# A change to a kernel

A Trainium2 kernel in Tile. Each change is traced through the code before it is run; then its result is given, and at the end why.

## The inputs

From the reference program:

~~~python
D_MODEL = 1024
BATCH = 1
SEQ = 256
DEPTH = 2
GRID_W = 64
CTX_LEN = 256
BLOCK_Q = 128
RET_CHUNK = 128
ROPE_THETA = 10000.0
EPS = 1e-6
RET_HEADS = 8
RET_HEAD_DIM = 64
GQA_HEADS = 8
GQA_KV_HEADS = 2
GQA_HEAD_DIM = 64
GQA_GROUP = GQA_HEADS // GQA_KV_HEADS
MLA_HEADS = 8
MLA_Q_RANK = 384
MLA_KV_RANK = 256
MLA_NOPE = 64
MLA_ROPE = 32
MLA_V = 64
FFN_DIM = 2816
N_EXPERTS = 8
TOP_K = 2
EXPERT_DIM = 3584
RET_W = RET_HEADS * RET_HEAD_DIM
GQA_QW = GQA_HEADS * GQA_HEAD_DIM
GQA_KW = GQA_KV_HEADS * GQA_HEAD_DIM
L0_WIDTHS = (RET_W, RET_W, RET_W, RET_W, GQA_QW, GQA_KW, GQA_KW)
L0_IN = sum(L0_WIDTHS)
L0_SPLITS = tuple(int(v) for v in np.cumsum(L0_WIDTHS)[:-1])
L1_WIDTHS = (MLA_Q_RANK, MLA_KV_RANK, MLA_ROPE)
L1_IN = sum(L1_WIDTHS)
L1_SPLITS = tuple(int(v) for v in np.cumsum(L1_WIDTHS)[:-1])
kernel_name = "hybrid_retention_gqa_mla_moe_dit"
~~~

The reference program's inputs, by name, type and shape:

~~~text
x: float32 [1, 256, 1024]
c: float32 [1, 1024]
ctx: float32 [1, 256, 1024]
c_ctx: float32 [1024]
l0_ada_w: float32 [1024, 6144]
l0_ada_b: float32 [6144]
l0_norm1_g: float32 [1024]
l0_norm2_g: float32 [1024]
l0_w_in: float32 [1024, 2816]
l0_ret_log_decay: float32 [2, 8]
l0_q_norm_g: float32 [64]
l0_k_norm_g: float32 [64]
l0_w_out: float32 [1024, 1024]
l0_ffn_w1: float32 [1024, 2816]
l0_ffn_w3: float32 [1024, 2816]
l0_ffn_w2: float32 [2816, 1024]
l1_ada_w: float32 [1024, 6144]
l1_ada_b: float32 [6144]
l1_norm1_g: float32 [1024]
l1_norm2_g: float32 [1024]
l1_w_in: float32 [1024, 672]
l1_q_lora_g: float32 [384]
l1_kv_lora_g: float32 [256]
l1_w_uq: float32 [384, 768]
l1_w_ukv: float32 [256, 1024]
l1_q_nope_g: float32 [64]
l1_q_rope_g: float32 [32]
l1_k_nope_g: float32 [64]
l1_k_rope_g: float32 [32]
l1_w_out: float32 [512, 1024]
l1_router: float32 [1024, 8]
l1_exp_w1: float32 [8, 1024, 3584]
l1_exp_w3: float32 [8, 1024, 3584]
l1_exp_w2: float32 [8, 3584, 1024]
~~~

## The kernel

This version passes the check below. Parts that the changes do not touch are left out, as marked.

~~~python
from contextlib import ExitStack
import concourse.bass as bass
import concourse.tile as tile
from concourse import mybir
from concourse.masks import make_identity
from concourse._compat import with_exitstack
F32 = mybir.dt.float32
F32R = mybir.dt.float32r
I32 = mybir.dt.int32
AF = mybir.ActivationFunctionType
ALU = mybir.AluOpType
AX = mybir.AxisListType
PSUM = bass.MemoryType.PSUM
P = 128
D = 1024
KD = D // P
# ... lines 17 to 40 left out
def hybrid_kernel(ctx: ExitStack, tc: tile.TileContext, i, out):
    nc = tc.nc
    ACT, DVE, PE = nc.scalar, nc.vector, nc.tensor
    const = ctx.enter_context(tc.tile_pool(name="const", bufs=1))
    res = ctx.enter_context(tc.tile_pool(name="res", bufs=1))
    small = ctx.enter_context(tc.tile_pool(name="small", bufs=2))
    modp = ctx.enter_context(tc.tile_pool(name="modp", bufs=1))
    units = ctx.enter_context(tc.tile_pool(name="units", bufs=2))
    psp = ctx.enter_context(tc.tile_pool(name="psp", bufs=1, space=PSUM))
    cnt = [0]
    def nm(s):
        cnt[0] += 1
        return f"{s}_{cnt[0]}"
    def psum(tag):
        return psp.tile([P, 512], F32, tag=tag, bufs=BANKS[tag], name=nm("ps"))
    def v3(ap, a):
        return ap.rearrange("p (a b) -> p a b", a=a)
    def mm(o, l, r, start, stop):
        PE.matmul(o, l, r, start=start, stop=stop)
    UR = (units, "uraw", 2)
    rings = {"raw": [UR] * 2, "H": [(units, "uH", 2)] * 2, "L": [(units, "uL", 2)] * 2}
# ... lines 62 to 65 left out
        return pool.tile([P, 2048], F32 if kind == "raw" else F32R, tag=tag, bufs=n, name=nm(tag))
    def load_unit(src, shape):
        n = shape[0] * shape[1]
        t = ring_tile("raw")
        nc.sync.dma_start(v3(t[:, :n], shape[0]), src)
        return t
    def split_to(H, L, src, inorder=False):
        h = ACT.copy(H, src)
        l = DVE.tensor_sub(L, src, H.bitcast(F32))
        if inorder:
            tc.keep_in_program_order(h)
            tc.keep_in_program_order(l)
    def split_unit(src, shape):
        n = shape[0] * shape[1]
        raw = load_unit(src, shape)
        H, L = ring_tile("H"), ring_tile("L")
# ... lines 82 to 85 left out
    def tok(t):
        return slice(t * P, (t + 1) * P)
# ... lines 88 to 94 left out
        ps = {t: psum(tag) for t, tag in zip(toks, tags)}
        for k0 in range(0, ktiles, kmax):
# ... lines 97 to 111 left out
        for _, f in rows_pieces(*args):
# ... lines 113 to 126 left out
        for _, _, f in sorted(todo, key=lambda x: x[:2]):
            f()
    def rstd(ms, n, scale=None):
# ... lines 130 to 137 left out
        DVE.tensor_scalar(ii, a.bitcast(I32), 1, None, op0=ALU.logical_shift_right)
        DVE.tensor_scalar(y.bitcast(I32), ii, -1.0, MAGIC, op0=ALU.mult, op1=ALU.add)
        DVE.tensor_scalar(a, a, -0.5, None, op0=ALU.mult)
        for _ in range(3):
# ... lines 142 to 175 left out
    class Ada:
# ... lines 177 to 186 left out
        def step(self, n=1):
            for _ in range(n):
                if self.k == KD:
                    return
                raw = self.load(self.k)
# ... lines 192 to 201 left out
        ps = psum("T")
# ... lines 203 to 220 left out
    def gate_rows(row, j0, s, pool, tag, bufs=1):
# ... lines 222 to 228 left out
    def add_gated(ps, g, xr, t, c0, cn, pool, tag="gtmp", bufs=2):
# ... lines 230 to 232 left out
    def norm_rows(xr, pool, junk=None, tag="xn", act=()):
        ms = small.tile([P, 2], F32, tag="ms", name=nm("ms"))
        xn = []
        if not junk:
            both = pool.tile([P, 2, D], F32, tag=tag, bufs=1, name=nm("xn"))
        for t in range(2):
            o = pool.tile([P, D], F32, tag=junk, bufs=1, name=nm("xn")) if junk else both[:, t, :]
            ACT.activation(o, xr[:, t, :], AF.Square, scale=1.0 / 32.0, accum_out=ms[:, t:t + 1])
            xn.append(xr[:, t, :] if junk else o)
        rs = rstd(ms, 2)
# ... lines 243 to 248 left out
    def mod_split(xn, s1, sh, s, pool, X, col0, hft="hf", kps=range(KD // 2)):
        for kp in kps:
# ... lines 251 to 254 left out
            hf = pool.tile([P, 2, 256], F32, tag=hft, bufs=2, name=nm("hf"))
            for kk in range(2):
# ... lines 257 to 262 left out
                else:
                    ACT.activation(hf[:, kk, :], src, AF.Identity, scale=s1[:, k, s:s + 1],
                                   bias=0.0 if sh is None else sh[:, k, s:s + 1])
            g, r = 2 * kp // X.per, 2 * kp % X.per
            split_to(X.hs[g][:, r:r + 2, col0:col0 + 256], X.ls[g][:, r:r + 2, col0:col0 + 256], hf)
    def softmax_rows(ps, nk, scale, pool, sums, col, bufs=3):
# ... lines 269 to 278 left out
    x_r = load_res("rx", i["x"])
# ... lines 280 to 300 left out
        ps = psum("T")
# ... lines 302 to 308 left out
    xp = ctx.enter_context(tc.tile_pool(name="xp", bufs=1))
    l0 = ctx.enter_context(ExitStack())
    la = l0.enter_context(tc.tile_pool(name="la", bufs=1))
    lt = l0.enter_context(tc.tile_pool(name="lt", bufs=2))
    X_TAGS = (("a0", "a2"), ("h0", "h1"))
    def x_tiles(n):
        return [xp.tile([P, 4, 512], F32R, tag=tg, name="x1" + tg) for tg in X_TAGS[n]]
    X = Split(*([t] for t in x_tiles(0)), 4)
    keep_rings = dict(rings)
    CB, H2, H3 = ((xp, t, 1) for t in ("xn", "h2", "h3"))
# ... lines 319 to 323 left out
        us = [ring_tile("raw") for _ in range(2)]
# ... lines 325 to 328 left out
        ps = psum(("ada", "o")[q % 2])
# ... lines 330 to 354 left out
        for kp in range(KD // 2):
# ... lines 356 to 373 left out
        hf = lt.tile([P, 512], F32, tag="hf", bufs=2, name=nm("hf"))
# ... lines 375 to 405 left out
    cb = xp.tile([P, 2048], F32, tag="xn", name="cb")
# ... lines 407 to 417 left out
    sg = res.tile([P, 4, 512], F32, tag="rc", name="sg")
    gq = {}
    ss = small.tile([P, 40], F32, tag="ss40", bufs=1, name="ss")
# ... lines 421 to 431 left out
    DVE.tensor_scalar(lg256, lgt, 256.0, None, op0=ALU.mult)
# ... lines 433 to 471 left out
    def gqa_scores(t, hp):
# ... lines 473 to 475 left out
        for hf in range(2):
# ... lines 477 to 481 left out
        rc = small.tile([P, 2], F32, tag="grc", bufs=3, name=nm("grc"))
# ... lines 483 to 495 left out
        for half in range(n // 2):
# ... lines 497 to 509 left out
            tmp = lt.tile([P, 512], F32, tag="hf", bufs=2, name=nm("osum"))
# ... lines 511 to 519 left out
    def rv_evac(u):
        def evac(t, ps):
# ... lines 522 to 526 left out
            vc = lt.tile([P, 4, 64], F32, tag="hf", bufs=2, name=nm("vc"))
            DVE.scalar_tensor_tensor(vc, mu.unsqueeze(2).to_broadcast([P, 4, 64]), -1.0 / 64.0, v, op0=ALU.mult, op1=ALU.add)
            hs = slice(4 * u, 4 * u + 4)
            for hf in range(2):
                h2 = slice(4 * u + hf, 4 * u + 4, 2)
                split_to(rv[t][:, h2, hf, :], rv[t][:, h2, 1 - hf, :], vc[:, hf::2, :])
        return evac
    def cols_chunks(w, c0, evacs):
        ws = []
        def chunk(b, n, st):
            if not ws:
                ws.extend(split_unit(w_src(w, 0, KD, c0, 256), (KD, 256)))
            if n == 0:
                st["ps"] = psum("mm")
            ps, (wh, wl) = st["ps"], ws
            if n < 2:
                for k in range(4 * n, 4 * n + 4):
                    mm(ps, wh[:, k, tok(b)], X.H(k, slice(0, 512)), k == 0, False)
                    mm(ps, wh[:, k, tok(b)], X.L(k, slice(0, 512)), False, False)
            else:
                for k in range(KD):
                    mm(ps, wl[:, k, tok(b)], X.H(k, slice(0, 512)), False, k == KD - 1)
                evacs[b](ps)
        out = []
        for b in range(2):
            st = {}
            out.append([(1, lambda b=b, n=n, st=st: chunk(b, n, st)) for n in range(3)])
# ... lines 554 to 570 left out
    for t in (2, 3, 0, 1):
        for hp in range(4):
            if (t, hp) == (3, 0):
                heads.append((0.1, lambda: gqa_pre(0)))
            heads.append((1 if t < 2 else 0.5, lambda t=t, hp=hp: gqa_scores(t, hp)))
            if heads[1:]:
                heads.append((2 if t < 2 else 1, gqa_attend))
# ... lines 578 to 585 left out
    for hf in range(2):
        nc.gpsimd.memset(ones2[64 * hf:64 * hf + 64, hf:hf + 1], 1.0)
    def ret_masks(hp):
        W = []
        for hf in range(2):
# ... lines 591 to 593 left out
            ACT.activation(wb[:, 0, :], band[:, 2, :], AF.Identity, scale=lgt[:, 8 + h:9 + h])
            DVE.scalar_tensor_tensor(wf[:, 0, :], band[:, 1, :], lgt[:, h:h + 1], wb[:, 0, :], op0=ALU.mult, op1=ALU.add)
            ACT.activation(wf[:, 0, :], wf[:, 0, :], AF.Exp)
            DVE.tensor_add(wf[:, 0, P:2 * P], wf[:, 0, P:2 * P], ident)
            ACT.activation(wf[:, 1, :], band[:, 0, :], AF.Exp, scale=lgt[:, h:h + 1], bias=lg256[:, h:h + 1])
            ACT.activation(wb[:, 1, :], band[:, 0, :], AF.Exp, scale=nlg[:, h:h + 1], bias=lg256[:, 8 + h:9 + h])
            DVE.tensor_add(wf[:, 1, :], wf[:, 1, :], wb[:, 1, :])
            W.append(wf)
        return W
    rs = {}
    PAIRS = {"xx": (0, 0, 0), "xc": (0, 1, 1), "cc": (1, 1, 0)}
    def ret_scores(hp, part):
        qs, ks, _ = PAIRS[part]
        sps = [psum("S"), psum("S")]
        for kt in range(2):
            for hf in range(2):
                pr = slice(64 * hf, 64 * hf + 64)
# ... lines 611 to 613 left out
        for hf in range(2):
            f = lt.tile([P, 512], F32, tag="hf", bufs=2, name=nm("stf"))
            for kt in range(2):
                c = slice(256 * kt, 256 * kt + 256)
                DVE.scalar_tensor_tensor(f[:, c], sps[hf][:, c], 0.125,
                                         rs["W", hp][hf][:, PAIRS[part][2], P * (1 - kt):P * (1 - kt) + 256],
                                         op0=ALU.mult, op1=ALU.mult)
            st = lt.tile([P, 2, 512], F32R, tag="pt", bufs=4, name=nm("st"))
            split_to(st[:, 0, :], st[:, 1, :], f)
            sts.append(st)
        rs[part] = sts
    def ret_out(hp, part):
        qs, ks, _ = PAIRS[part]
        if part == "xx":
            rs["o"] = [psum("o"), psum("T")]
        for hf in range(2):
            o = rs["o"][hf][:, 256 * qs:256 * qs + 256]
            for kt in range(2):
                v = rv[2 * ks + kt][:, 2 * hp + hf, :, :].rearrange("p a c -> p (a c)")
                for p in range(2):
                    mm(o, v, rs[part][hf][:, p, 256 * kt:256 * kt + 256], part != "xc" and kt == 0 and p == 0,
                       part != "xx" and kt == 1 and p == 1)
        if part == "cc":
            oT = rs["oT", hp] = lt.tile([P, 512], F32, tag="sq", bufs=2, name=nm("oT"))
            for hf in range(2):
                a, b = slice(64 * hf, 64 * hf + 64), slice(64 - 64 * hf, 128 - 64 * hf)
                ACT.copy(oT[a, :], rs["o"][hf][b, :])
                DVE.tensor_add(oT[a, :], rs["o"][hf][a, :], oT[a, :])
    def ret_norm(hp):
        sq = lt.tile([P, 512], F32, tag="hf", bufs=2, name=nm("osq"))
        ACT.activation(sq, rs["oT", hp], AF.Square, scale=0.125)
# ... lines 645 to 651 left out
        rs["gs"] = gs
    def ret_gate(hp):
        tp = psum("T")
        for t in TOK:
            transpose(tp[:, tok(t)], rs["gs"][:, t, :, :].rearrange("p h d -> p (h d)"))
        DVE.tensor_mul(sg[:, :, tok(hp)], v3(tp[:, :], 4), v3(rs["oT", hp][:, :], 4))
    wps, wun = {}, {}
    def wo_load(ch, g):
        raw = ring_tile("raw")
        r3 = v3(raw[:, :], 4)
# ... lines 662 to 667 left out
        H, L = ring_tile("H"), ring_tile("L")
        split_to(H, L, raw)
        wun[ch, g] = v3(H[:, :], 4), v3(L[:, :], 4)
    WO_TAGS = {(0, 0): "mm", (0, 1): "mm", (0, 2): "ada", (0, 3): "S", (1, 0): "o", (1, 1): "S", (1, 2): "mm", (1, 3): "mm"}
    def wo_mm(ch, g, t):
# ... lines 673 to 676 left out
        H, L = cg if g else cr
        ps, (wh, wl) = wps[ch, t], wun[ch, g]
# ... lines 679 to 683 left out
    def ret_steps(hp):
        steps = [lambda: ret_scores(hp, "xx")]
        if hp:
            steps.append(lambda: ret_norm(hp - 1))
        steps += [lambda: ret_scores(hp, "xc"), lambda: ret_out(hp, "xx")]
        if hp:
            steps.append(lambda: ret_gate(hp - 1))
        if hp < 3:
            steps.append(lambda: rs.update({("W", hp + 1): ret_masks(hp + 1)}))
        steps += [lambda: ret_scores(hp, "cc"), lambda: ret_out(hp, "xc"), lambda: ret_out(hp, "cc")]
        return [(1, f) for f in steps]
    rs["W", 0] = ret_masks(0)
    for _, f in proj[0]:
        f()
    ada2 = Ada(0, 2)
    for hp in range(3):
        if hp == 1:
            tc.keep_in_program_order(ACT.activation(sg, sg, AF.Silu))
# ... lines 702 to 705 left out
    x_r = load_res("rx", i["x"])
    cr = [xp.tile([P, 4, 512], F32R, tag=f"a{n}", name=f"cr{n}") for n in (0, 2)]
    def cr_split(hp):
        split_to(v3(cr[0][:, hp, :], 4), v3(cr[1][:, hp, :], 4), sg[:, :, tok(hp)])
# ... lines 710 to 718 left out
    c_r = load_res("rc", i["ctx"])
    def wo_end(ch, t):
        wo_mm(ch, 0, t)
        add_gated(wps[ch, t], g1x if t < 2 else g1c, x_r if t < 2 else c_r, t % 2, 512 * ch, 512, lt, "prob", 4)
# ... lines 723 to 729 left out
    sh2 = mod_shift(mT, 2, "sh2_0")
    mT = mod_T(row2)
    s2 = mod_scale(mT, 0, "l0_norm2_g", "s2_0")
    hT = [xp.tile([P, 4, 512], F32R, tag=f"h{n}", name=f"h2{n}") for n in range(4)]
    X2 = Split(hT[:2], hT[2:], 4)
    xn = norm_rows(x_r, xp)
    for t in (2, 3):
        wo_mm(1, 1, t)
    for t in (2, 3):
        mod_split(xn, s2, sh2, 0, lt, X2, 0, kps=(2 * t - 4, 2 * t - 3))
        wo_end(1, t)
    l0.close()
    xq = ctx.enter_context(tc.tile_pool(name="xq", bufs=1))
# ... lines 743 to 747 left out
    xn = norm_rows(c_r, xp, tag="a0")
    mod_split(xn, s2, sh2, 1, ft, X, 256)
# ... lines 750 to 752 left out
    ada = Ada(1, 0)
    XS, CS, ALL = slice(0, 256), slice(256, 512), slice(0, 512)
    A = None
    def ffn_act(p1, p3, b, cs):
# ... lines 757 to 760 left out
        split_to(A.H(b, cs), A.L(b, cs), a[:, :n])
    def ffn_pair(part, b0, cs):
        f0, nb, n = PARTS[part][0] + b0, min(2, PARTS[part][1] - b0), cs.stop - cs.start
        ws = [split_unit(w_src(i[w], 0, KD, f0 * P, nb * P), (KD, nb * P)) for w in ("l0_ffn_w1", "l0_ffn_w3")]
        for b in range(nb):
            pp = []
            for w in ws:
                ps = psum("mm")
                block_cols(ps[:, :n], *w, tok(b), X, cs)
                pp.append(ps)
            ffn_act(*pp, b0 + b, cs)
    def ffn_down(part, s):
        f0, nf = PARTS[part]
        for ch in range(2):
            for t, ps in rows_gemm(A, i["l0_ffn_w2"], nf, 512 * ch, 512, (2 * s, 2 * s + 1),
                                   ("S", "S") if ch == 0 else ("T", "T"), w0=f0).items():
                add_gated(ps, (g2x, g2c)[s], (x_r, c_r)[s], t % 2, 512 * ch, 512, ft)
    def new_A():
        aT = [xp.tile([P, 4, 512], F32R, tag=f"a{n}", name=nm(f"a{n}")) for n in range(4)]
        return Split(aT[:2], aT[2:], 4)
    for part in range(2):
        A = new_A()
        f0, nf = PARTS[part]
        for b0 in range(0, nf, 2):
# ... lines 785 to 796 left out
            ada.step()
        for ch in range(2):
            for t, ps in rows_gemm(A, i["l0_ffn_w2"], nf, 512 * ch, 512, TOK, ("S", "S", "T", "T"), w0=f0).items():
                add_gated(ps, g2x if t < 2 else g2c, x_r if t < 2 else c_r, t % 2, 512 * ch, 512, ft)
    row0 = ada.row()
# ... lines 802 to 804 left out
    def new_A1():
        t = [xp.tile([P, 8, 256], F32R, tag=f"a{n}", name=nm(f"a{n}")) for n in range(4)]
        return Split(t[0:1], t[1:2], 8), Split(t[2:3], t[3:4], 8, 256)
    Ax, Ac = new_A1()
    half = []
    def blk(n, s=1):
        b0, w = 2 * (n // 2), n % 2
        ws = split_unit(w_src(i[("l0_ffn_w1", "l0_ffn_w3")[w]], 0, KD, (PARTS[2][0] + b0) * P, 2 * P), (KD, 2 * P))
        ps = psum("mm")
        for b in range(2):
            block_cols(ps[:, 256 * b:256 * b + 256], *ws, tok(b), X, (XS, CS)[s])
        half.append(ps)
        if w:
            p1, p3 = half
            half.clear()
# ... lines 820 to 823 left out
            split_to(A.hs[0][:, b0:b0 + 2, :], A.ls[0][:, b0:b0 + 2, :], v3(a[:, :], 2))
# ... lines 825 to 832 left out
    h3x = [xq.tile([P, KD, 256], F32R, tag=f"xp{n}", name=f"h3x{n}") for n in range(2)]
# ... lines 834 to 844 left out
    mk = [xp.tile([96, 8, 256], F32, tag=f"a{2 * n}", name=f"mk{n}") if n == 0 else None for n in range(2)]
    mv = [xp.tile([P, 2, 2, 512], F32R, tag=f"a{2 * n + 1}", name=f"mv{n}") if n == 0 else None for n in range(2)]
    def lora_T(rows, n, gname, X):
        for b in range(n // P):
# ... lines 849 to 853 left out
            ACT.activation(f, tp[:, :256], AF.Identity, scale=vecT[:, g0:g0 + 1])
            split_to(X.H(b, slice(0, 256)), X.L(b, slice(0, 256)), f)
    def lora(ps, n):
        ms = small.tile([P, 2], F32, tag="ms", name=nm("lms"))
        rows = []
        for t in range(2):
            r = ft.tile([P, 384], F32, tag="lr", bufs=2, name=nm("lr"))
            ACT.activation(r[:, :n], ps[t][:, :n], AF.Square, accum_out=ms[:, t:t + 1])
            rows.append(r)
        rs = rstd(ms, 2, 1.0 / n)
        for t in range(2):
            ACT.activation(rows[t][:, :n], ps[t][:, :n], AF.Identity, scale=rs[:, t:t + 1])
# ... lines 866 to 879 left out
    def rope_keys(s):
# ... lines 881 to 885 left out
        rs = rstd(ms, 2, 1.0 / 32.0)
        DVE.tensor_mul(k, k, rs.unsqueeze(2).to_broadcast([P, 2, 32]))
# ... lines 888 to 894 left out
    def kv_mm(CK, s, tt, ws, tags):
        wh, wl = ws
        for ch in range(2):
            cs = slice(512 * ch, 512 * ch + 512)
# ... lines 899 to 901 left out
    def kv_rows(pp, s, tt, kr_, rs2=None):
# ... lines 903 to 905 left out
        for ch in range(2):
            ACT.activation(s3[:, 4 * ch:4 * ch + 4, :], v3(pp[ch][:, :], 4)[:, :, :64], AF.Square, scale=0.125)
        DVE.reduce_sum(kss, s3, axis=AX.X)
        rs = rstd(kss, 8, 1.0 if rs2 is None else rs2[1][:, tt:tt + 1])
        ACT.copy(kr_[:, :, 64:], krr[:, 2 * s + tt, :].unsqueeze(1).to_broadcast([P, 8, 32]))
        for ch in range(2):
            hs = slice(4 * ch, 4 * ch + 4)
            u, rb = v3(pp[ch][:, :], 4)[:, :, :64], rs[:, hs].unsqueeze(2).to_broadcast([P, 4, 64])
            if rs2 is None:
                DVE.tensor_mul(kr_[:, hs, :64], u, rb)
            else:
                DVE.scalar_tensor_tensor(kr_[:, hs, :64], u, rs2[0][:, tt:tt + 1], rb, op0=ALU.mult, op1=ALU.mult)
        for ch in range(2):
            u = v3(pp[ch][:, :], 4)[:, :, 64:]
            H, L = (v3(mv[s][:, p, tt, 256 * ch:256 * ch + 256], 4) for p in range(2))
            if rs2 is None:
                split_to(H, L, u)
            else:
                r = rs2[0][:, tt:tt + 1]
                ACT.activation(H, u, AF.Identity, scale=r)
                DVE.scalar_tensor_tensor(L, u, r, H.bitcast(F32), op0=ALU.mult, op1=ALU.subtract)
# ... lines 927 to 938 left out
    def q_rows(pp, t):
# ... lines 940 to 945 left out
        DVE.tensor_scalar(qss[:, :8], qss[:, :8], 0.5, None, op0=ALU.mult)
        rs = rstd(qss, 16, 1.0 / 32.0)
        qr_ = kr_tile()
        for ch in range(2):
            u = v3(pp[ch][:, :384], 4)
            hs = slice(4 * ch, 4 * ch + 4)
            DVE.tensor_mul(qr_[:, hs, :64], u[:, :, :64], rs[:, hs].unsqueeze(2).to_broadcast([P, 4, 64]))
            DVE.tensor_mul(qr_[:, hs, 64:], u[:, :, 64:],
                           rs[:, 8 + 4 * ch:12 + 4 * ch].unsqueeze(2).to_broadcast([P, 4, 32]))
# ... lines 955 to 964 left out
    def kr_tile(tag="gx", bufs=1):
        if tag == "xn":
            return v3(xp.tile([P, 2048], F32, tag=tag, name=nm("krx"))[:, :768], 8)
        return v3(fa.tile([P, D], F32, tag=tag, bufs=bufs, name=nm("krx"))[:, :768], 8)
    blk(0)
    blk(1)
    xn = norm_rows(x_r, xp)
    mod_split(xn, s1, sh1, 0, ft, X3, 0)
    shc = [small.tile([P, KD], F32R, tag=f"shc{n}", bufs=1, name=f"shc{n}") for n in range(2)]
    split_to(*shc, sh1[:, :, 1])
    SHC = SplitRow(*shc)
    blk(2)
    ps_k, ps_b = [psum("S") for _ in range(2)], psum("o")
    for k0 in (0, 4):
        ws = split_unit(w_src(w_in1, k0, 4, 384, 288), (4, 288))
        for t in range(2):
            unit_rows(ps_k[t][:, :288], X3, *ws, k0, 4, KD, tok(t))
        unit_rows(ps_b[:, :288], SHC, *ws, k0, 4, KD, tok(0))
# ... lines 983 to 988 left out
    ps_q = rows_gemm(X3, w_in1, KD, 0, 384, (0, 1), ("o", "ada"))
# ... lines 990 to 995 left out
    pk = kv_mm(CK, 0, 0, ws, ("S", "S"))
    lora_T(rows_q, 384, "l1_q_lora_g", CQ)
    k0 = kv_rows(pk, 0, 0, kr_tile())
    pk = kv_mm(CK, 0, 1, ws, ("o", "ada"))
    blk(5)
    k1 = kv_rows(pk, 0, 1, kr_tile("xn"))
    ws = [split_unit(w_src(i["l1_w_uq"], 0, 3, 384 * ch, 384), (3, 384)) for ch in range(2)]
    blk(6)
    kv_T(k0, 0, 0)
    q0 = q_rows(q_mm(0, ws, ("S", "S")), 0)
    blk(7)
    kv_T(k1, 0, 1)
    mqt = xp.tile([96, 2, 4, 256], F32, tag="xn", name="mq")
    mq = [mqt[:, n, :, :] for n in range(2)]
    pq = q_mm(1, ws, ("o", "ada"))
    f0, nf = PARTS[2]
    msc = small.tile([P, 2, 2], F32, tag="msc", bufs=1, name="msc")
    h3c = [xp.tile([P, KD, 256], F32R, tag=f"h{n}", name=f"h3c{n}") for n in range(2)]
    C3 = Split(h3c[:1], h3c[1:], KD)
    rings["raw"] = [UR] * 2 + [(xq, "xp0", 1), (xq, "xp1", 1), (xp, "h2", 1)]
    ada1 = Ada(1, 1)
    ada1.step(2)
    def c_half(ch, pss):
        for t, ps in pss.items():
            add_gated(ps, g2c, c_r, t % 2, 512 * ch, 512, ft)
        for t in range(2):
            o = ft.tile([P, 512], F32, tag="a", bufs=2, name=nm("csq"))
            ACT.activation(o, c_r[:, t, 512 * ch:512 * ch + 512], AF.Square, scale=1.0 / 32.0,
# ... lines 1024 to 1030 left out
    pc = rows_gemm(A, i["l0_ffn_w2"], nf, 512, 512, (2, 3), ("S", "S"), w0=f0)
# ... lines 1032 to 1035 left out
    ps_k = [psum("mm") for _ in range(2)]
# ... lines 1037 to 1045 left out
    rs = rstd(ms, 2)
    rows, ms = [], small.tile([P, 2], F32, tag="ms", name=nm("cms"))
    for t in range(2):
        r = ft.tile([P, 384], F32, tag="lr", bufs=2, name=nm("lr"))
        DVE.scalar_tensor_tensor(r[:, :256], ps_k[t][:, :256], rs[:, t:t + 1], cbias[:, :256], op0=ALU.mult, op1=ALU.add)
        rows.append(r)
# ... lines 1052 to 1054 left out
    for t in range(2):
        DVE.scalar_tensor_tensor(krr[:, 2 + t, :], ps_k[t][:, 256:288], rs[:, t:t + 1], cbias[:, 256:288],
                                 op0=ALU.mult, op1=ALU.add)
# ... lines 1058 to 1063 left out
    mk[1] = xp.tile([96, 8, 256], F32, tag="a2", name="mk1")
    mv[1] = xp.tile([P, 2, 2, 512], F32R, tag="a3", name="mv1")
# ... lines 1066 to 1068 left out
    pk = [kv_mm(CK, 1, tt, ws, (("S", "S"), ("mm", "mm"))[tt]) for tt in range(2)]
    ada1.step(2)
    kc = [kv_rows(pk[0], 1, 0, kr_tile(), (rs2, rs2q))]
    row1 = ada1.row()
    ada2 = Ada(1, 2, "o")
    ada2.step(2)
    kv_T(kc[0], 1, 0)
    kc.append(kv_rows(pk[1], 1, 1, kr_tile(), (rs2, rs2q)))
    ada2.step(2)
    kv_T(kc[1], 1, 1)
    fts.close()
    lt = l1.enter_context(tc.tile_pool(name="l1t", bufs=2))
    o12 = xp.tile([P, 2, 4, 256], F32R, tag="h3", name="o12")
    O = Split([o12[:, 0, :, :]], [o12[:, 1, :, :]], 4)
    xnL = res.tile([P, 2, D], F32R, tag="rc", name="xnL")
    xnH = xq.tile([P, 2, D], F32R, tag="xp0", name="xnH")
    routS = fa.tile([P, KD, NE], F32, tag="routS", name="routS")
    shR = fa.tile([P, NE], F32, tag="shR", name="shR")
    st = {}
    mqueue = []
    def mla_scores(t, h):
        if h % 2 == 0:
            st["sum", t, h // 2] = small.tile([P, 2], F32, tag="msum", name=nm("msum"))
        ps = psum("S")
        for s in range(2):
            mm(ps[:, 256 * s:256 * s + 256], mq[h // 4][:, h % 4, tok(t)], mk[s][:, h, :], True, True)
        mqueue.append(softmax_rows(ps, 512, 96.0 ** -0.5, lt, st["sum", t, h // 2], h % 2, 4))
    def mla_attend(t, hp, between):
        pr = [mqueue.pop(0) for _ in range(2)]
        rc = small.tile([P, 2], F32, tag="mrc", name=nm("mrc"))
        DVE.reciprocal(rc, st["sum", t, hp])
        rw = lt.tile([P, 2, 64], F32, tag="rw", bufs=1, name=nm("rw"))
        DVE.tensor_copy(rw, rc.unsqueeze(2).to_broadcast([P, 2, 64]))
        pts = []
        for half in range(2):
            tp = psum("T")
            for j in range(2):
                for hf in range(2):
                    transpose(tp[:, tok(2 * j + hf)], pr[hf][:, tok(2 * half + j)])
            pt = lt.tile([P, 2, 512], F32R, tag="probT", bufs=2, name=nm("probT"))
            split_to(pt[:, 0, :], pt[:, 1, :], tp)
            pts.append(pt)
            if between:
                between.pop(0)()
        o_ps = psum("o")
        mm(o_ps[:, 256:384], rw.rearrange("p a b -> p (a b)"), ident, True, True)
        for kt in range(4):
            r = slice(256 * (kt % 2), 256 * (kt % 2) + 256)
# ... lines 1117 to 1124 left out
        for hf in range(2):
            r = slice(64 * hf, 64 * hf + 64)
            DVE.tensor_mul(ov[r, :], o_ps[r, tok(hf)], rb[r, :])
        split_to(o12[:, 0, hp, tok(t)], o12[:, 1, hp, tok(t)], ov)
    wo_raw = []
    def w_out_gated(c):
        raw = load_unit(w_src(i["l1_w_out"], 0, 4, 512 * c, 512), (4, 512))
        for k in range(4):
            nc.gpsimd.tensor_mul(raw[:, 512 * k:512 * k + 512], raw[:, 512 * k:512 * k + 512], g1x[:, 512 * c:512 * c + 512])
        wo_raw.append(raw)
    def out_proj(t, hp):
        if "w" not in st:
            st["w"] = []
            for raw in wo_raw:
                H, L = ring_tile("H"), ring_tile("L")
                split_to(H, L, raw)
                st["w"].append((v3(H[:, :], 4), v3(L[:, :], 4)))
        if hp == 0:
            st["ops"] = [psum("mm") for _ in range(2)]
        for ch in range(2):
            wh, wl = st["w"][ch]
            ps = st["ops"][ch]
# ... lines 1147 to 1163 left out
    ACT.activation(zero, ident, AF.Copy, scale=0.0)
    def route(t, also=lambda n: None):
        ms = small.tile([P, 2], F32, tag="ms2", name=nm("ms2"))
        for ch in range(2):
            cs = slice(512 * ch, 512 * ch + 512)
            DVE.tensor_add(x_r[:, t, cs], x_r[:, t, cs], st["ops"][ch])
            o = fa.tile([P, 512], F32, tag="ck", name=nm("xsq"))
            ACT.activation(o, x_r[:, t, cs], AF.Square, scale=1.0 / 32.0, accum_out=ms[:, ch:ch + 1])
        also(0)
        tT = fa.tile([P, KD, P], F32, tag="cq", name="tT")
        for ch in range(2):
            tp = psum("T")
            for k in range(4):
                transpose(tp[:, tok(k)], x_r[:, t, tok(4 * ch + k)])
            ACT.copy(tT[:, 4 * ch:4 * ch + 4, :], v3(tp[:, :], 4))
        also(1)
        if t == 0:
            st["rt"] = psum("ada")
        lps = st["rt"][:, NE * t:NE * t + NE]
        for k in range(KD):
            mm(lps, tT[:, k, :], routS[:, k, :], k == 0, k == KD - 1)
        DVE.tensor_add(ms[:, 0:1], ms[:, 0:1], ms[:, 1:2])
        rs = rstd(ms[:, 0:1], 1)
        ACT.activation(xnH[:, t, :], x_r[:, t, :], AF.Identity, scale=rs)
        also(2)
        DVE.scalar_tensor_tensor(lg[:, t, :], lps, rs, shR, op0=ALU.mult, op1=ALU.add)
        gt = small.tile([P, NE, NE], F32, tag="rgt", bufs=1, name=nm("rgt"))
        eq = small.tile([P, NE, NE], F32, tag="req", bufs=1, name=nm("req"))
        lj = lg[:, t, :].unsqueeze(1).to_broadcast([P, NE, NE])
        le = lg[:, t, :].unsqueeze(2).to_broadcast([P, NE, NE])
        DVE.tensor_tensor(gt, lj, le, op=ALU.is_gt)
        DVE.tensor_tensor(eq, lj, le, op=ALU.is_equal)
        DVE.tensor_mul(eq, eq, tri)
        DVE.tensor_add(gt, gt, eq)
        DVE.reduce_sum(rank[:, t, :], gt, axis=AX.X)
        DVE.tensor_scalar(sel[:, t, :], rank[:, t, :], 1.5, None, op0=ALU.is_lt)
        st["rs", t] = rs
        pps = st["rt"][:, NE * (t + 2):NE * (t + 3)]
        tmp = const.tile([P, NE], F32, tag="rtmp", name=nm("rtmp"))
        DVE.tensor_scalar(tmp, sel[:, t, :], -4096.0, 4096.0, op0=ALU.mult, op1=ALU.add)
        also(3)
        for t_ in range(t + 1):
            mm(pps, trit[:, t - t_, :], sel[:, t_, :], t_ == 0, t_ == t)
        DVE.tensor_add(pos[:, t, :], tmp, pps)
        select(S0, 0, 0, t)
        also(4)
        if t == 0:
            xn_low(0)
    def select(S, half, e, t):
        ins = DVE.tensor_tensor(S[:, t, :, :], iota[:, half, :].unsqueeze(1).to_broadcast([P, 2, P]),
# ... lines 1214 to 1232 stand in the diff
            cs = slice(c, c + 512)
            tc.keep_in_program_order(DVE.scalar_tensor_tensor(
                xnL[:, t, cs], x_r[:, t, cs], st["rs", t], xnH[:, t, cs].bitcast(F32), op0=ALU.mult, op1=ALU.subtract))
    g1x = gate_rows(row1, 0, 0, fa, "gc")
    sh2 = mod_shift(mod_T(row1), 2, "sh2_1")
    S0 = modp.tile([P, 2, 2, P], F32R, tag="adab", name="S0")
    pairs = [(t, hp) for t in range(2) for hp in range(4)]
    ada2.step(2)
    for hf in range(2):
        mla_scores(0, hf)
    row2 = ada2.row()
    for n, (t, hp) in enumerate(pairs):
        nxt = [lambda q=q, hf=hf: mla_scores(q[0], 2 * q[1] + hf) for q in pairs[n + 1:n + 2] for hf in range(2)]
        mla_attend(t, hp, nxt)
        if n < 2:
            w_out_gated(n)
        if n == 1:
            s2 = mod_scale(mod_T(row2), 0, "l1_norm2_g", "s2_1")
            DVE.tensor_mul(routS, rout, s2[:, :, 0:1].to_broadcast([P, KD, NE]))
            lps = psum("ada")
            for k in range(KD):
                mm(lps[:, :NE], sh2[:, k, 0:1].to_broadcast([P, P]), rout[:, k, :], k == 0, k == KD - 1)
# ... lines 1255 to 1265 left out
    rings["raw"], ringpos["raw"] = [UR] * 2, 0
    first = [(load_unit(w_src(i["l1_exp_w1"][0], k0, 4, 0, 512), (4, 512)), ring_tile("H"), ring_tile("L")) for k0 in (0, 4)]
# ... lines 1268 to 1270 left out
    gathers = {1: [(0, "S")], 2: [(1, "S")], 3: [(2, "o"), (3, "mm")]}
    def fill(n):
        for kp, tag in gathers.get(n, ()):
            gather_first(kp, tag)
        for p, u, c in quarters.get(n, ()):
            raw, H, L = first[u]
            cs = slice(512 * c, 512 * c + 512)
            if p == "H":
                ins = ACT.copy(H[:, cs], raw[:, cs])
            else:
                ins = DVE.tensor_sub(L[:, cs], raw[:, cs], H[:, cs].bitcast(F32))
            tc.keep_in_program_order(ins)
    fill(-1)
    route(1, fill)
    table(AF.Silu)
    l1.close()
# ... lines 1287 to 1293 stand in the diff
    def weights():
        for m, r in ((m1, 0.0), (m2, 1.0)):
            tc.keep_in_program_order(DVE.tensor_scalar(m, rank, r, None, op0=ALU.is_equal))
        v1 = const.tile([P, 2], F32, tag="v1", name="v1")
        v2 = const.tile([P, 2], F32, tag="v2", name="v2")
        tmp = const.tile([P, 2, NE], F32, tag="rtmp", name="rtmp2")
        DVE.tensor_mul(tmp, m1, lg)
        DVE.reduce_sum(v1, tmp, axis=AX.X)
        DVE.tensor_mul(tmp, m2, lg)
        DVE.reduce_sum(v2, tmp, axis=AX.X)
# ... lines 1304 to 1307 left out
        DVE.tensor_scalar(wt1, e2, 1.0, None, op0=ALU.add)
# ... lines 1309 to 1314 left out
    def count():
        ps = psum("ada")
        for t in range(2):
            tc.keep_in_program_order(PE.matmul(ps[:, :NE], trit[:, 1, :], sel[:, t, :], start=t == 0, stop=t == 1))
        cmax = const.tile([P, 1], F32, tag="cmax", name="cmax")
        tc.keep_in_program_order(DVE.reduce_max(cmax, ps[:, :NE], axis=AX.X))
        DVE.tensor_copy(cmi, cmax)
    def moe(half):
        STs, xe, Ss = {}, {}, {}
        def gather_begin(e):
            if e == 0 and half == 0:
                Ss[e] = S0
            else:
# ... lines 1328 to 1335 stand in the diff
                for t in range(2):
                    transpose(tp[:, tok(2 * ee + t)], Ss[e][:, t, ee, :].bitcast(F32))
            for ee in range(2):
# ... lines 1339 to 1373 stand in the diff
                transpose(tp[:, tok(b)], a[:, tok(b)])
            aa = mo.tile([P, 2, 4, P], F32R, tag="aa", bufs=2, name=nm("aa"))
            split_to(aa[:, 0, :, :], aa[:, 1, :, :], v3(tp[:, :], 4))
            return aa
        def second(e, j, aa, yps, then=None):
            for u in range(2):
                if u and then:
                    then()
                r0 = (4 * j + 2 * u) * P
                wh, wl = split_unit(i["l1_exp_w2"][e, r0:r0 + 2 * P, :].rearrange("(k p) c -> p k c", p=P), (2, D))
                for ch in range(2):
                    cs = slice(512 * ch, 512 * ch + 512)
                    for k in range(2):
                        b = 2 * u + k
                        mm(yps[ch], aa[:, 0, b, :], wh[:, k, cs], j == 0 and b == 0, False)
                        mm(yps[ch], aa[:, 1, b, :], wh[:, k, cs], False, False)
                for ch in range(2):
                    cs = slice(512 * ch, 512 * ch + 512)
                    for k in range(2):
                        b = 2 * u + k
                        mm(yps[ch], aa[:, 0, b, :], wl[:, k, cs], False, j == NJ - 1 and b == 3)
        def second_last(e, j, aa, yps):
            y = mo.tile([P, 2, D], F32R, tag="y", name=nm("y"))
            for ch in range(2):
                cs = slice(512 * ch, 512 * ch + 512)
                for b0, n in ((0, 4),) if ch == 0 else ((0, 2), (2, 2)):
                    wh, wl = split_unit(w_src(i["l1_exp_w2"][e], 4 * j + b0, n, 512 * ch, 512), (n, 512))
                    for b in range(n):
                        mm(yps[ch], aa[:, 0, b0 + b, :], wh[:, b, :], False, False)
                        mm(yps[ch], aa[:, 1, b0 + b, :], wh[:, b, :], False, False)
                    for b in range(n):
                        mm(yps[ch], aa[:, 0, b0 + b, :], wl[:, b, :], False, b0 + b == 3)
                y_parts(yps, (ch,), y)
                scatter(e, y, (("o", "ada"), ("mm", "mm"))[ch], (ch,))
                for t in range(2):
                    nc.sync.dma_start(outv[:, t, cs], x_r[:, t, cs])
        def y_parts(yps, chs=(0, 1), y=None):
            if y is None:
                y = mo.tile([P, 2, D], F32R, tag="y", name=nm("y"))
            for ch in chs:
                cs = slice(512 * ch, 512 * ch + 512)
                g = mo.tile([P, 512], F32, tag="hf", name=nm("yg"))
                DVE.tensor_mul(g, yps[ch], g2[ch])
                split_to(y[:, 0, cs], y[:, 1, cs], g)
            return y
        def scatter(e, y, tags=("o",), chs=(0, 1)):
            n = 0
            for t in range(2):
                for ch in chs:
                    cs = slice(512 * ch, 512 * ch + 512)
                    ps = psum(tags[n % len(tags)])
                    n += 1
                    l = STs[e][:, tok(t)]
                    mm(ps, l, y[:, 0, cs], True, False)
                    mm(ps, l, y[:, 1, cs], False, True)
                    DVE.scalar_tensor_tensor(x_r[:, t, cs], ps, gat[:, t, e:e + 1], x_r[:, t, cs],
                                             op0=ALU.mult, op1=ALU.add)
        gather_begin(0)
# ... lines 1432 to 1439 stand in the diff
        pend, yst, yps = None, None, None
        for e in range(NE):
            for j in range(NJ):
                x_ = xe[e]
                XE = Split([x_[:, 0, :, :]], [x_[:, 1, :, :]], KD)
                pp = []
                for wi, w in enumerate((i["l1_exp_w1"], i["l1_exp_w3"])):
                    ps = psum("mm")
# ... lines 1448 to 1467 stand in the diff
                a = mo.tile([P, 512], F32, tag="a", name=nm("ma"))
                tc.keep_in_program_order(ACT.activation(a, pp[0], AF.Silu))
                DVE.tensor_mul(a, a, pp[1])
                if e == 0 and j == 0:
                    gather_S(0)
                if half == 0 and e == 0 and j == 1:
                    weights()
                    count()
                    for ch in range(2):
# ... lines 1477 to 1481 left out
                if end:
                    aa = []
                    def then():
                        aa.append(transposed(a))
                if pend is not None:
# ... lines 1487 to 1489 left out
                if j == 0:
                    yps = [psum("S"), psum("S")]
                pend = (e, j, a, yps)
        second_last(pend[0], pend[1], aa[0], pend[3])
# ... lines 1494 to 1520 left out
def kernel(**inputs):
# ... lines 1522 to 1533 left out
    out = nc.dram_tensor("out_0_dram", (1, NT, D), F32, kind="ExternalOutput").ap()
# ... lines 1535 to 1538 left out
~~~

## The check

Each version is built for the chip and then run in the instruction-level simulator with its race detector on. The run must end, and the outputs must be finite and agree with the reference within bounds. A version can fail by a data race, a semaphore race, a deadlock, NaN or inf, wrong values, a read of memory that it has not written, or a refusal by the build. The simulator fills memory that was never written with NaN and refuses most reads of bytes that still belong to an earlier tile. Tile gives a tile its slot at its first write; tiles of one tag take their slots in the order in which the code first writes them, while other ready work may be reordered; a deadlock over slots is found when the kernel is built.

## Change 1, to the kernel above

~~~diff
--- before.py
+++ after.py
@@ -1214,19 +1214,20 @@
                                 pos[:, t, e:e + 2].unsqueeze(2).to_broadcast([P, 2, P]), op=ALU.is_equal)
         if e:
             tc.keep_in_program_order(ins)
-    def gather_mm(ps, S, kp, ts):
+    def gather_mm(ps, S, es, kp, ts):
+        w = P * (es.stop - es.start)
         for kk in range(2):
-            o = ps[:, 256 * kk:256 * kk + 256]
+            o = ps[:, w * kk:w * kk + w]
             for t in ts:
                 for x_ in (xnH, xnL):
-                    mm(o, x_[:, t, tok(2 * kp + kk)], S[:, t, :, :].rearrange("p a b -> p (a b)"),
+                    mm(o, x_[:, t, tok(2 * kp + kk)], S[:, t, es, :].rearrange("p a b -> p (a b)"),
                        len(ts) == 2 and x_ is xnH and t == 0,
                        x_ is xnL and t == 1 and (kk == 1 or len(ts) == 2))
     first_ps = []
     def gather_first(kp, tag):
         ps = psum(tag)
         tc.keep_in_program_order(PE.matmul(ps, zero, zero[:, 0:1].to_broadcast([P, 512]), start=True, stop=False))
-        gather_mm(ps, S0, kp, (0,))
+        gather_mm(ps, S0, slice(0, 1), kp, (0,))
         first_ps.append(ps)
     def xn_low(t):
         for c in range(0, D, 512):
@@ -1287,7 +1288,8 @@
     mo = ctx.enter_context(tc.tile_pool(name="mo", bufs=1))
     steady = [UR] * 2 + [(xq, "xp1", 1)] + [(xp, t, 1) for t in ("h0", "h1", "h2", "a0", "a2", "xn")] + [(mo, "raw", 2)] * 2
     H3, Y = (xp, "h3", 1), (mo, "y", 1)
-    rings["raw"] = (steady + [H3, Y]) * 3 + steady + [H3] + steady * 80
+    A3 = (xp, "a3", 1)
+    rings["raw"] = (steady[:-2] + [A3] + steady[-2:] + [H3, Y]) * 2 + (steady + [H3, Y]) * 1 + steady + [H3] + steady * 80
     ringpos["raw"] = 2
     outv = rows_view(out)
     g2 = {}
@@ -1328,8 +1330,9 @@
                 Ss[e] = modp.tile([P, 2, 2, P], F32R, tag="adab", name=nm("S"))
                 for t in range(2):
                     select(Ss[e], half, e, t)
-            for ee in range(2):
-                xe[e + ee] = xp.tile([P, 2, KD, P], F32R, tag=("a1", "a3", "h3")[(e + ee) % 3], name=nm("xe"))
+        def x_rows(es):
+            for e in es:
+                xe[e] = xp.tile([P, 2, KD, P], F32R, tag=("a1", "a3", "h3")[e % 3], name=nm("xe"))
         def gather_S(e):
             tp = psum("T")
             for ee in range(2):
@@ -1339,35 +1342,28 @@
                 s = mo.tile([P, 256], F32R, tag="ST", bufs=4, name=nm("ST"))
                 ACT.copy(s, tp[:, 256 * ee:256 * ee + 256])
                 STs[e + ee] = s
-        def gather_step(e, kp, tag=None):
-            if e == 0 and half == 0:
+        def gather_step(es, kp, tag=None):
+            S, ss, w = Ss[es[0] & ~1], slice(es[0] % 2, es[0] % 2 + len(es)), P * len(es)
+            if tag and half == 0:
                 ps = first_ps[kp]
-                gather_mm(ps, Ss[e], kp, (1,))
+                gather_mm(ps, S, ss, kp, (1,))
             else:
                 ps = psum(tag or ("ada", "o")[kp % 2])
-                gather_mm(ps, Ss[e], kp, (0, 1))
-            hf = hf_tile(kp, tag)
+                gather_mm(ps, S, ss, kp, (0, 1))
+            if tag and kp % 2 == 0:
+                spare.append(mo.tile([P, 2, 2, 256], F32, tag="aa", bufs=2, name=nm("mhf")))
+            hf = spare[-1][:, kp % 2, :, :] if tag else mo.tile([P, 2, 256], F32, tag="hf", name=nm("mhf"))
             for kk in range(2):
                 k = 2 * kp + kk
-                o = ps[:, 256 * kk:256 * kk + 256]
+                o = ps[:, w * kk:w * kk + w]
                 if tag and kk:
-                    DVE.tensor_scalar(hf[:, kk, :], o, s2[:, k, 0:1], sh2[:, k, 0:1], op0=ALU.mult, op1=ALU.add)
+                    DVE.tensor_scalar(hf[:, kk, :w], o, s2[:, k, 0:1], sh2[:, k, 0:1], op0=ALU.mult, op1=ALU.add)
                 else:
-                    ACT.activation(hf[:, kk, :], o, AF.Identity, scale=s2[:, k, 0:1], bias=sh2[:, k, 0:1])
-            def split(ee, pin=False):
-                x_ = xe[e + ee]
-                split_to(x_[:, 0, 2 * kp:2 * kp + 2, :], x_[:, 1, 2 * kp:2 * kp + 2, :], hf[:, :, tok(ee)], pin)
-            split(0)
-            if not tag:
-                split(1)
-            return split
-        def hf_tile(kp, tag):
-            if tag:
-                if kp % 2 == 0:
-                    spare.append(mo.tile([P, 2, 2, 256], F32, tag="aa", bufs=2, name=nm("mhf")))
-                return spare[-1][:, kp % 2, :, :]
-            return mo.tile([P, 2, 256], F32, tag="hf", name=nm("mhf"))
-        spare, seconds = [], []
+                    ACT.activation(hf[:, kk, :w], o, AF.Identity, scale=s2[:, k, 0:1], bias=sh2[:, k, 0:1])
+            for n, e in enumerate(es):
+                x_ = xe[e]
+                split_to(x_[:, 0, 2 * kp:2 * kp + 2, :], x_[:, 1, 2 * kp:2 * kp + 2, :], hf[:, :, tok(n)])
+        spare = []
         def transposed(a):
             tp = psum("T")
             for b in range(4):
@@ -1432,8 +1428,9 @@
         if half == 0:
             xn_low(1)
             fill(5)
+        x_rows((0,))
         for kp in range(KD // 2):
-            seconds.append(gather_step(0, kp, ("ada", "o", "S", "S")[kp]))
+            gather_step((0,), kp, ("ada", "o", "S", "S")[kp])
             if half == 0:
                 fill(6 + kp)
         ready = [(v3(H[:, :], 4), v3(L[:, :], 4)) for _, H, L in first] if half == 0 else []
@@ -1448,20 +1445,22 @@
                     for k0 in (0, 4):
                         wh, wl = ready.pop(0) if ready else split_unit(w_src(w[e], k0, 4, 512 * j, 512), (4, 512))
                         unit_rows(ps, XE, wh, wl, k0, 4, KD, tok(0))
-                        if seconds and wi == 1:
-                            for _ in range(2):
-                                seconds.pop(0)(1, True)
                         if wi == 0 and k0 == 0:
                             if pend is not None:
                                 pend = (pend[0], pend[1], transposed(pend[2]), pend[3])
                             if yst is not None and j == 1:
                                 scatter(*yst)
                                 yst = None
+                        if e == 0 and k0 == 4 and j in (4, 5):
+                            if (j, wi) == (4, 0):
+                                x_rows((1,))
+                            gather_step((1,), 2 * j - 8 + wi)
                         if wi == 0 and k0 == 4 and e % 2 == 1 and e < NE - 1:
                             if j == 1:
                                 gather_begin(e + 1)
+                                x_rows((e + 1, e + 2))
                             if 2 <= j < 6:
-                                gather_step(e + 1, j - 2)
+                                gather_step((e + 1, e + 2), j - 2)
                             if j == 6:
                                 gather_S(e + 1)
                     pp.append(ps)
~~~

### Trace

1. The hunks in order.
- `gather_mm`: takes `es`; output width `w = P * (es.stop - es.start)`; moving operand `S[:, t, es, :]`.
- `gather_first`: passes `slice(0, 1)`, so banks S, S, o, mm receive 128-wide outputs.
- `rings["raw"]`: inserts `(xp, "a3", 1)` twice.
- `gather_begin` loses the `xe` allocation; new `x_rows(es)` makes it on tags a1, a3, h3.
- `gather_step`: takes an expert tuple; `first_ps` chosen by `tag and half == 0`; `hf[:, kk, :w]`; splits at once; `seconds` and `hf_tile` go.
- Prologue: `x_rows((0,))`, `gather_step((0,), kp, tag)`.
- Main loop: `seconds.pop` removed; expert 1 gathered at e=0, j=4,5; `x_rows((e + 1, e + 2))` at odd e.

2. Are the accumulation flags still right at w=128? `gather_first` writes zeros over 512 columns with `start=True`. The Trainium skill ("PSUM — Partial Sum Buffer") states that such a matmul clears the bank's bits and sets those of the columns it writes, here all 512. With ts=(0,), `len(ts) == 2` is false, so kk=0 adds on columns 0:128 and kk=1 on 128:256. `gather_step((0,), kp, tag)` with half 0 gives ss=slice(0,1), w=128, the same columns, ts=(1,), stop at kk=1. For expert 1 (no tag): ts=(0,1), start at xnH, t=0 for each kk. The kk=0 group finishes its four matmuls before kk=1 clears the bits, and clearing leaves data, so columns 0:128 keep their sum. Shapes: out [128,128], rhs `S[:, t, 1:2, :]` merges to [128,128]. The flags hold.

3. Indices of the new steps. `2 * j - 8 + wi`: (4,0)→0, (4,1)→1, (5,0)→2, (5,1)→3, all four kp. es=(1,): `Ss[0]`, ss=slice(1,2). `select(S0, 0, 0, t)` writes both experts (`pos[:, t, e:e + 2]`). es=(2,3): `Ss[2]`, slice(0,2), w=256, as before. `hf[:, kk, :128]` is written and `hf[:, :, tok(0)]` read, so no unwritten column is touched. xe[1] is complete at e=0, j=5, before e=1, j=0. S0 holds tag adab until that read; `Ss[2]` is first written at e=1, j=1, later in program order.

4. PSUM tags ada and o during e=0, j=4,5. `count()` uses ada at j=1 and frees it with `reduce_max`; lines 1477 to 1481 are left out. `yps` sits on S. `scatter(*yst)` uses o only from e=1. Each new `ps` is read by two ACT activations right after its matmuls and released. The `mo` tag hf has one slot, and each tile is consumed by `split_to` in the same call.

5. Size of the a3 slot. A raw tile is [P,2048] F32, 8192 bytes per partition; xe is 2·8·128·4 = 8192 bytes. No growth. The earlier a3 user `mv[1]` is last read in `mla_attend`, before the MoE.

6. Count raw tiles per j. `steady` has 2+1+6+2 = 11 entries. Up-projection: 2 wi × 2 k0 = 4 units; `second`: 2 units, once `pend` exists. j=0: `ready` supplies 2, so 2 loads, no `second`. j=1 onward: 6 each. `ringpos` starts at 2. The body of `ring_tile` is left out; one entry per call is read from `ringpos["raw"] = 2` after two `first` loads. Positions: j=0: 2–3; j=1: 4–9; j=2: 10–15; j=3: 16–21; j=4: 22–27; j=5: 28–33; j=6: 34–39. NJ = 3584/512 = 7. So e=1: j=0: 40–45; j=1: 46–51; j=2: 52–57.

7. Place the ring entries. New period: 9 + A3 + 2 + H3 + Y = 14. A3 at 9 and 23; H3 at 12, 26, then third block 28–40 gives H3 39, Y 40; `steady` 41–51; last H3 at 52. Y at 13, 27, 40. In the passing code: period 13, Y at 12, 25, 38; H3 at 11, 24, 37, and 39+11 = 50. So the last H3 moves from 50 to 52 and the last Y from 38 to 40.

8. Does a3 deadlock? Position 9 is the second `w2` unit of `second` in j=1; position 23 is wi=0, k0=4 in j=4. The raw tile is read by `split_unit` at once, and `x_rows((1,))` with the first split into xe[1] follows in the same k0 trip. Raw tile first, then xe[1]; the raw's readers ACT.copy and tensor_sub precede it. No A3 entry follows 23. The order of first writes matches the order of release.

9. Does h3 deadlock at position 52? Position 52 is e=1, j=2, wi=0, k0=0. `x_rows((2, 3))` runs at j=1, but Tile gives the slot at the first write. xe[2] has tag index 2 % 3 = 2, h3, and is first written in `gather_step((2,3), 0)` at j=2, wi=0, k0=4, with position 53 loaded just before. The raw at 52 is written and split one trip earlier, so it releases h3 before xe[2] needs it. The margin is one unit. Had j=0 run a `second`, the shift would move 52 earlier, not later. Extra raw loads in the omitted lines would also move it earlier. xe[3] takes a1 after xe[0]'s last read at e=0, j=6.

10. Does y deadlock at position 40? Position 40 is e=1, j=0, first unit. The first y tile comes from `y_parts` after `second` of pend (0,6), which runs at the end of e=1, j=0 (positions 44–45); lines 1487 to 1489 are left out, but `yps` of expert 0 is complete only then. Raw at 40 precedes it in program order and is split at once. No Y entry comes later.

11. Second half. `moe(half)` for half 1 would take no `first_ps`: `psum(tag)` with ts=(0,1), w=128, self-started groups. `Ss[0]` comes from `gather_begin(0)`. Lines 1494 to 1520 are left out, including the ring state there; if the ring continues, only `steady` entries remain, and a3 is free for xe[1] after xe[7] (7 % 3 = 1). Ring length grows by two entries.

12. Removed `seconds` pops. They pinned program order for the second split only; spare tiles on tag aa (bufs 2) are now released sooner, before `transposed` needs the slots. Data order is still tracked by Tile through each tile's accesses. Added ACT work uses Identity, between Silu calls, with the same operands as existing steps.

13. Weighing. No unwritten read, flag error or slot cycle was found. The riskiest new accesses are the raw tiles on a3 at position 23 and h3 at position 52. Both are closed by `split_unit` standing before `gather_step` in program order, so each raw is released before xe's first write. The residual doubt is the unit count over omitted lines: fewer loads per trip cannot arise from the printed loop. The forecast is a pass.

Verdict before the run: it passes the check (chance of passing: 80 in 100).

### Result

The version passed the check.

## Why change 1 passed

A near version deadlocked:

~~~text
DeadlockException: Deadlock detected!
Tile h3_1567_9165 (needed by I-9166, InstDMACopy from kernel.py::70) is waiting for a slot of tag 'h3' of pool 'xp' (bufs=1); all of that tag's slots are held by xe_1539_9029.
Tile uraw_1620_9449 (needed by I-9450, InstDMACopy from kernel.py::70) is waiting for a slot of tag 'uraw' of pool 'units' (bufs=2); all of that tag's slots are held by uraw_1570_9183, uraw_1574_9204.
Tile xp1_1627_9488 (needed by I-9489, InstDMACopy from kernel.py::70) is waiting for a slot of tag 'xp1' of pool 'xq' (bufs=1); all of that tag's slots are held by xp1_1577_9222.
[cut]
~~~

From that version to this one (the hunks that bear on the fault; 7 others are left out):

~~~diff
--- before.py
+++ after.py
@@ -1276,7 +1287,8 @@
     l1.close()
     mo = ctx.enter_context(tc.tile_pool(name="mo", bufs=1))
-    steady = [UR] * 2 + [(xq, "xp1", 1), (xq, "xp0", 1)] + [(xp, t, 1) for t in ("h0", "h1", "h2", "a0", "a2", "xn")] + [(mo, "raw", 2)] * 2
+    steady = [UR] * 2 + [(xq, "xp1", 1)] + [(xp, t, 1) for t in ("h0", "h1", "h2", "a0", "a2", "xn")] + [(mo, "raw", 2)] * 2
     H3, Y = (xp, "h3", 1), (mo, "y", 1)
-    rings["raw"] = (steady + [H3, Y]) * 3 + steady + [H3] + steady * 80
+    A3 = (xp, "a3", 1)
+    rings["raw"] = (steady[:-2] + [A3] + steady[-2:] + [H3, Y]) * 2 + (steady + [H3, Y]) * 1 + steady + [H3] + steady * 80
     ringpos["raw"] = 2
     outv = rows_view(out)
@@ -1319,6 +1331,7 @@
                 for t in range(2):
                     select(Ss[e], half, e, t)
-            for ee in range(2):
-                xe[e + ee] = xp.tile([P, 2, KD, P], F32R, tag=("a1", "a3", "h3")[(e + ee) % 3], name=nm("xe"))
+        def x_rows(es):
+            for e in es:
+                xe[e] = xp.tile([P, 2, KD, P], F32R, tag=("a1", "a3", "h3")[e % 3], name=nm("xe"))
         def gather_S(e):
             tp = psum("T")
@@ -1447,9 +1452,14 @@
                                 scatter(*yst)
                                 yst = None
+                        if e == 0 and k0 == 4 and j in (4, 5):
+                            if (j, wi) == (4, 0):
+                                x_rows((1,))
+                            gather_step((1,), 2 * j - 8 + wi)
                         if wi == 0 and k0 == 4 and e % 2 == 1 and e < NE - 1:
                             if j == 1:
                                 gather_begin(e + 1)
+                                x_rows((e + 1, e + 2))
                             if 2 <= j < 6:
-                                gather_step(e + 1, j - 2)
+                                gather_step((e + 1, e + 2), j - 2)
                             if j == 6:
                                 gather_S(e + 1)
~~~

The tightest place is `rings["raw"]`, which lends the one-slot tags a3 and h3 to weight loads before `xe` tiles take them. The rule comes from the check's statement: a tile gets its slot at its first write, and tiles of one tag are first written in code order. Each borrowed entry must therefore be loaded before the `xe` tile of that tag is first written, or after that tile's last read.

From `ringpos["raw"] = 2`, with 2 loads at j=0 and 6 per later trip, e=1, j=2 starts at position 52. `gather_step((e + 1, e + 2), j - 2)` first writes xe[2], on h3, after load 53. With an 11-entry `steady` and two A3 entries the last H3 stands at 14+14+13+11 = 52, in time. A3 at 23 is the last load before xe[1] is first written.

In the near version `steady` held `(xq, "xp0", 1)`, 12 entries, so the last H3 stood at 3·14+12 = 54. The message shows that load waiting for h3, held by `xe_1539_9029`. That tile is xe[2], the first `xe` on h3 (2 % 3 = 2), whose last read is at e=2, behind that load. The uraw and xp1 waits follow from it. That build gives no program. The kernel before the change had H3 at 50. An H3 at 53 is not run.

On a chip. No chip run of this version is shown, and a pass in the simulator leaves that open.

The trace in hindsight. Steps 7 and 9 decided it: the last H3 at position 52 is loaded before xe[2] is first written after load 53. The positions recount as given (A3 at 9 and 23, Y at 13, 27, 40).

Steps 6 and 10 rested on left-out lines: the body of `ring_tile` and the call of `second`. Step 5 took the last read of `mv[1]` from unprinted lines, and step 11 left the half-1 ring state open. The pass settles these for the check. The near version's deadlock, at 54 by the same count, supports the load count of step 6.

To carry over. When a change adds or removes entries in a ring of tile tags that borrows one-slot tags from long-lived tiles, recount the position of each borrowed entry against the loads per loop trip. Where the long-lived tile's last read depends on that load or on work behind it, each must be loaded before the long-lived tile of that tag is first written, or after that tile's last read.
